# A change to a kernel

A Trainium2 kernel in Tile for eight cores. Each change is traced through the code before it is run; then its result is given, and at the end why.

## The inputs

From the reference program:

~~~python
D_MODEL = 1024
BATCH = 1
SEQ = 512
DEPTH = 2
GRID_W = 64
CTX_LEN = 256
HEAD_DIM = 64
N_HEADS_A = 8
N_KV_A = 2
N_HEADS_B = 8
N_HEADS_C = 8
N_KV_C = 2
MIX_WIDTH = HEAD_DIM * (N_HEADS_A + N_HEADS_B + N_HEADS_C)
Q_BLOCK = 128
NB_ROWS = 8
NB_COLS = 16
WINDOW = 128
ROPE_THETA = 10000.0
EPS = 1e-6
IN_SIZES = (
    N_HEADS_A * HEAD_DIM, N_KV_A * HEAD_DIM, N_KV_A * HEAD_DIM,
    N_HEADS_B * HEAD_DIM, N_HEADS_B * HEAD_DIM, N_HEADS_B * HEAD_DIM,
    N_HEADS_C * HEAD_DIM, N_KV_C * HEAD_DIM, N_KV_C * HEAD_DIM,
    MIX_WIDTH,
)
IN_WIDTH = sum(IN_SIZES)
kernel_name = "hybrid_parallel_groups_flow_backbone"
_drawn_inputs = setup_float32
def setup_float32(seed: int = 0) -> dict:
    key = jax.random.key(0)
    ks = jax.random.split(key, 14)
    f32 = jnp.float32
    n_rel = (2 * NB_ROWS - 1, 2 * NB_COLS - 1)
    return {
        "x": jax.random.normal(ks[0], (BATCH, SEQ, D_MODEL), f32),
        "c": jax.random.normal(ks[1], (BATCH, D_MODEL), f32),
        "ctx": jax.random.normal(ks[2], (BATCH, CTX_LEN, D_MODEL), f32),
        "c_ctx": jax.random.normal(ks[3], (D_MODEL,), f32),
        "norm_w": 1.0 + 0.05 * jax.random.normal(ks[4], (DEPTH, D_MODEL), f32),
        "ada_w": jax.random.normal(ks[5], (DEPTH, D_MODEL, 3 * D_MODEL), f32) * D_MODEL ** -0.5,
        "ada_b": 0.02 * jax.random.normal(ks[6], (DEPTH, 3 * D_MODEL), f32),
        "w_in": jax.random.normal(ks[7], (DEPTH, D_MODEL, IN_WIDTH), f32) * D_MODEL ** -0.5,
        "w_out": jax.random.normal(ks[8], (DEPTH, MIX_WIDTH, D_MODEL), f32) * MIX_WIDTH ** -0.5,
        "q_norm_a": 1.0 + 0.05 * jax.random.normal(ks[9], (DEPTH, HEAD_DIM), f32),
        "k_norm_a": 1.0 + 0.05 * jax.random.normal(ks[10], (DEPTH, HEAD_DIM), f32),
        "rpb_b": 0.1 * jax.random.normal(ks[11], (DEPTH, N_HEADS_B) + n_rel, f32),
        "sink_c": 0.5 * jax.random.normal(ks[12], (DEPTH, N_HEADS_C), f32),
        "final_norm_w": 1.0 + 0.05 * jax.random.normal(ks[13], (D_MODEL,), f32),
    }
def setup_float32(seed=0):
    import zlib
    import numpy as np
    out = dict(_drawn_inputs(seed))
    spreads = {}
    factors = {'norm_w': 2.723,
     'ada_b': 2.702,
     'q_norm_a': 8.0,
     'k_norm_a': 8.0,
     'rpb_b': 8.0,
     'sink_c': 64.0}
    for name, (base, spread) in spreads.items():
        noise = np.random.default_rng([zlib.crc32(name.encode()), seed]).standard_normal(out[name].shape)
        drawn = base * np.exp(spread * noise) if base else spread * noise
        out[name] = __import__('jax').numpy.asarray(drawn.astype(out[name].dtype))
    for name, factor in factors.items():
        out[name] = (out[name] * factor).astype(out[name].dtype)
    return out
def setup_inputs():
    return {k: jnp.asarray(v).astype(jnp.bfloat16) for k, v in setup_float32(0).items()}
~~~

## The kernel

This version passes the check below. Parts that the changes do not touch are left out, as marked.

~~~python
import numpy as np
from concourse import mybir
import concourse.bass as bass
A = mybir.AluOpType
F = mybir.ActivationFunctionType
X = mybir.AxisListType.X
bf = mybir.dt.bfloat16
f16 = mybir.dt.float16
f32 = mybir.dt.float32
CORES = ("core_a", "core_b", "hbm")
G8 = [list(range(8))]
NEG = -1.0e30
# ... lines 13 to 21 left out
def _consts():
# ... lines 23 to 39 left out
    S = np.concatenate([-sin, sin], 1).reshape(4, 128, 64).transpose(1, 0, 2)
# ... lines 41 to 59 left out
class Plan:
    LAT = 200.0
    SAME = {"PE": 0.0, "DVE": 130.0, "ACT": 190.0, "POOL": 100.0, "X": 0.0}
# ... lines 63 to 65 left out
    def add(self, eng, dur, fn, r=(), w=(), at=0.0, fill=False):
        if fill:
            self.fills[len(self.tasks)] = dur if eng == "ANY" else {eng: dur}
            dur = 0.0
        self.tasks.append((eng, float(dur), fn, tuple(r), tuple(w), float(at)))
    def run(self):
# ... lines 72 to 74 left out
        for i, (eng, dur, fn, r, w, at) in enumerate(self.tasks):
            for k in r:
                deps[i] |= set(wr.get(k, ())[-1:])
                rd.setdefault(k, []).append(i)
            for k in w:
                deps[i] |= set(wr.get(k, ())[-1:]) | set(rd.get(k, ()))
                wr.setdefault(k, []).append(i)
# ... lines 82 to 84 left out
        for i in range(n):
            for d in deps[i]:
                succ[d].append(i)
# ... lines 88 to 95 left out
        for i, t in enumerate(self.tasks):
            for k in t[3] + t[4]:
                b = _buf(k)
                if b is not None:
                    bufs[i].add(b)
                    users.setdefault(b, []).append(i)
# ... lines 102 to 119 left out
        while left:
            best, seen = None, []
            for i in left:
# ... lines 123 to 129 left out
                seen.append((st, i))
# ... lines 131 to 144 left out
            for b in bufs[i]:
                if b not in alloc:
                    alloc.add(b)
                    order.setdefault(b.tag, []).append(b)
        used = {}
        for i in sorted(self.fills):
            best = None
            for eng, dur in self.fills[i].items():
                need = dur + 100.0 if eng == "POOL" else 0.55 * dur
# ... lines 154 to 164 left out
        for i in sorted(range(n), key=lambda i: (start[i], i)):
            if self.tasks[i][0] == "ANY":
# ... lines 167 to 170 left out
def kernel(tc, ins, outs):
# ... lines 172 to 175 left out
    d_cs = nc.inline_tensor(cs_np.astype(mybir.dt.np(f16)), name="c_cs")
    d_own = nc.inline_tensor(own_np, name="c_own")
    pools = []
    def pool(**kw):
        p = tc.sbuf_pool(**kw)
        pools.append(p)
# ... lines 182 to 190 left out
    V, S, P, T, D = nc.vector, nc.scalar, nc.gpsimd, nc.tensor, nc.sync
    def after(inst, dep):
        tc.add_manual_dep(inst.ins, dep.ins.name, mybir.DependencyInfo(mybir.DependencyClass.Sync, mybir.DependencyReason.DATA), reason="order")
# ... lines 194 to 196 left out
    S.dma_start(out=cc2[:, 0, :], in_=ins["c"][0].rearrange("(p c) -> p c", p=128))
    D.dma_start(out=cc2[:, 1, :], in_=ins["c_ctx"][:].rearrange("(p c) -> p c", p=128))
    xl = cst.tile([96, 1024], bf, name="xl", tag="xl")
    D.dma_start(out=xl[0:64, :], in_=ins["x"][0])
    D.dma_start(out=xl[64:96, :], in_=ins["ctx"][0])
    idb = cst.tile([128, 128], bf, name="idb")
    ada = [cst.tile([128, 8, 384], bf, name="ada0", tag="ada")]
    D.dma_start(out=ada[0][:], in_=ins["ada_w"][0].rearrange("(p c) n -> p c n", p=128))
    S.dma_start(out=idb[:], in_=d_eye[:])
    S.activation(dum[:, 0:1], dum[:, 1:2], F.Tanh)
    nb = cst.tile([28, 128], bf, name="nb")
    D.dma_start(out=nb[0:16, :], in_=ins["norm_w"][:, :].rearrange("l (c p) -> (l c) p", p=128))
    D.dma_start(out=nb[16:22, :], in_=ins["ada_b"][:, :].rearrange("l (j p) -> (l j) p", p=128))
    wqk = cst.tile([128, 2, 2, 64], bf, name="wqk")
    for i, k in enumerate(("q_norm_a", "k_norm_a")):
        P.dma_start(out=wqk[:, :, i, :], in_=ins[k][:, :].rearrange("(o l) d -> o l d", o=1).broadcast_to([128, 2, 64]))
# ... lines 213 to 215 left out
    pid = D.partition_id()
    W = [cst.tile([128, 8, 1024], bf, name=f"W{l}", tag=f"w{l}") for l in range(2)]
    def load_w(l, part):
        src = ins["w_in"][l].rearrange("(c p) n -> p c n", p=128)
        r64 = pid * 64
        offs = [r64 + o for o in (0, 2304, 768, 1280, 1792, 3072, 4096, 3584)]
        return [D.dma_start(out=W[l][:, :, 64 * i:64 * i + 64], in_=src[:, :, bass.ds(offs[i], 64)]) for i in part]
    def load_kv(l):
        src = ins["w_in"][l].rearrange("(c p) n -> p c n", p=128)
        return [D.dma_start(out=W[l][:, :, 512 + 256 * i:768 + 256 * i], in_=src[:, :, o:o + 256]) for i, o in enumerate((512, 2816))]
    TK = cst.tile([96, 2, 2, 64], f32, name="TK")
    load_kv(0)
    for l in range(2):
        D.dma_start(out=stg[0:1, l, 48:513], in_=ins["rpb_b"][l, 0].rearrange("(o d) j -> o (d j)", o=1))
# ... lines 230 to 233 left out
    snk = cst.tile([128, 2], bf, name="snk")
    def loads_after_mod(dep):
        ds = [D.dma_start(out=TK[:, :, 1, :], in_=d_own[bass.ds(pid * 96, 96), :].rearrange("t (q d) -> t q d", q=2))]
        ds += load_w(0, range(4))
        ds.append(D.dma_start(out=d_stg[:, :].rearrange("(o l) j -> o l j", o=1), in_=stg[:]))
        for d in ds:
            after(d, dep)
    def loads_after_hx(dep):
        ds = [D.dma_start(out=cs[:].rearrange("p a b c -> p (a b c)"), in_=d_cs[:])]
# ... lines 243 to 249 stand in the diff
        ds += load_bias(1)
        ds += load_kv(1)
        ds += load_w(1, range(8))
        for d in ds:
            after(d, dep)
    HB = [[cst.tile([128, 14, 64], bf, name=f"HB{l}{q}", tag=("hb1" if q else f"hb0{l}")) for q in range(2)] for l in range(1)]
    BT = [cst.tile([128, 14, 64], bf, name=f"BT{l}") for l in range(2)]
    def load_bias(l):
        ds = []
        if l == 1:
            HB.append([cst.tile([128, 14, 64], bf, name=f"HB{l}{q}", tag=("hb1" if q else f"hb0{l}")) for q in range(2)])
        for q in range(2):
            for h in range(2):
                d0 = (1 - h) if q == 0 else h
                v = d_stg[l]
                src = bass.AP(v.tensor, v.offset + 31 * d0, [(1, 64), (31, 14), (1, 64)])
                ds.append(D.dma_start(out=HB[l][q][64 * h:64 * h + 64, :, :], in_=src))
        return ds
    def mask_q(l):
        P.tensor_tensor(HB[l][0][:], HB[l][0][:], mq.unsqueeze(1).broadcast_to([128, 14, 64]), A.add)
    def mask_t(l):
        P.tensor_tensor(BT[l][:], HB[l][1][:, ::-1, ::-1], mtr.unsqueeze(1).broadcast_to([128, 14, 64]), A.add)
    WO = [cst.tile([128, 3, 4, 1024], bf, name=f"WO{l}", tag=f"wo{l}") for l in range(2)]
    def load_wo(l):
        w = ins["w_out"][l]
        return [D.dma_start(out=WO[l][:, i], in_=w[512 * i:512 * i + 512, :].rearrange("(p d) n -> p d n", p=128)) for i in (1, 0, 2)]
    mhalf = cst.tile([128, 4], f32, name="mhalf")
    P.memset(mhalf[:], -0.5)
    onesb = cst.tile([128, 128], bf, name="onesb")
    P.memset(onesb[:], 1.0)
    epsc = cst.tile([128, 1], f32, name="epsc")
    P.memset(epsc[:], 1e-6)
# ... lines 282 to 287 stand in the diff
    idh = cst.tile([128, 128], f16, name="idh")
    nbT = cst.tile([128, 22], f32, name="nbT")
    modall = [cst.tile([128, 8, 3, 2], f32, name=f"modall{l}") for l in range(2)]
    sx = [cst.tile([128, 8, 2], f32, name=f"sx{l}") for l in range(2)]
    def mod_mm(l, pm):
        for j in range(3):
            for c in range(8):
                T.matmul(pm[:, 4 * j:4 * j + 4], lhsT=ada[l][:, c, 128 * j:128 * j + 128], rhs=ch[:, c, :], start=(c == 0), stop=(c == 7))
    def mod_sum(l, pm, m1, m2):
        pmv = pm[:, 0:12].rearrange("p (j e v) -> p j e v", j=3, e=2)
        V.tensor_tensor(m1[:], pmv[:, :, 0, :], nbT[:, 16 + 3 * l:19 + 3 * l].unsqueeze(2).broadcast_to([128, 3, 2]), A.add)
        return V.tensor_tensor(m2[:], pmv[:, :, 1, :], m1[:], A.add)
    def mod_scale(l):
        ma = modall[l][:].rearrange("p r j v -> p (r j) v")
        return V.scalar_tensor_tensor(sx[l][:], ma[:, 8:16, :], 1.0, nbT[:, 8 * l:8 * l + 8].unsqueeze(2).broadcast_to([128, 8, 2]), A.add, A.mult)
    CW = cst.tile([128, 4, 2, 64], f32, name="CW")
    SW = cst.tile([128, 4, 2, 64], f32, name="SW")
    wq32 = cst.tile([128, 2, 2, 64], f32, name="wq32")
    def rope_a(l, E, part):
        if part == 0:
            E.tensor_tensor(CW[:, :, 0, :], cs[:, 0], wq32[:, l, 0, :].unsqueeze(1).broadcast_to([128, 4, 64]), A.mult)
        if part == 1:
            for a, b in ((0, 32), (32, 0)):
                E.tensor_tensor(SW[:, :, 0, a:a + 32], cs[:, 1, :, a:a + 32], wq32[:, l, 0, b:b + 32].unsqueeze(1).broadcast_to([128, 4, 32]), A.mult)
        if part == 2:
            E.tensor_copy(CW[:, :, 1, :], cs[:, 0])
            E.tensor_copy(SW[:, :, 1, :], cs[:, 1])
    def rope_k(l, E):
        E.tensor_tensor(TK[:, 0, 0, :], TK[:, 0, 1, :], wq32[0:96, l, 1, :], A.mult)
        for a, b in ((0, 32), (32, 0)):
            E.tensor_tensor(TK[:, 1, 0, a:a + 32], TK[:, 1, 1, a:a + 32], wq32[0:96, l, 1, b:b + 32], A.mult)
# ... lines 319 to 325 left out
    sd = cst.tile([128, 96], f32, name="sd")
# ... lines 327 to 333 left out
    RX = cst.tile([128, 2, 8, 64], f16, name="RX", tag="stg")
# ... lines 335 to 346 left out
    def bc(ap, shape):
        return ap.broadcast_to(shape)
# ... lines 349 to 353 left out
    def h4(hf):
        return slice(4 * hf, 4 * hf + 4)
    def table(add, func, r, w):
        add("ACT", 1400, lambda: S.activation(dum[:, 0:1], dum[:, 1:2], func), r, w)
    def inv_rms(add, v, r):
        sl = (xx, cx)[v]
        n = sl.stop - sl.start
        pr = psum("one")
        def mm():
            for c in range(8):
                T.matmul(pr()[:, 0:n], lhsT=onesb[:], rhs=sqt[:, c, sl], start=(c == 0), stop=(c == 7))
        add("PE", 300, mm, r, [pr, ("pr", v)])
        add("ACT", 145 + 0.83 * n, lambda: S.activation(sd[:, sl], pr()[:, 0:n], F.Sqrt, bias=epsc[:]), [pr, "sqrt"], [("sd", v)])
        add("DVE", 65 + 6.3 * n, lambda: V.reciprocal(rsb[:, sl], sd[:, sl]), [("sd", v)], [("rs", v)])
    def warm(add, n, r, tag="pp"):
        pw = psum(tag)
        def mm():
            for _ in range(n):
                T.matmul(pw()[:], lhsT=onesb[:], rhs=onesb[:].unsqueeze(1).broadcast_to([128, 4, 128]), start=True, stop=True)
        add("PE", 265 * n, mm, r, [pw])
    def start_plan(cc):
        pl = Plan()
        add = pl.add
# ... lines 377 to 379 left out
        for k, t in (("cc2", 2300), ("idb", 3400), ("ada", 6450), ("nb", 6600), ("xl", 3900), ("wqk", 6600), ("cs", 0)):
            add("X", 0, None, [], [k], at=t)
        add("ACT", 110, lambda: S.activation(sg[:], cc2[:], F.Tanh, scale=0.5), ["cc2"], ["sg"])
        table(add, F.Sqrt, ["sg"], ["sqrt"])
        add("DVE", 85, lambda: V.scalar_tensor_tensor(cf[:], sg[:], 1.0, cc2[:], A.add, A.mult), ["sg", "cc2"], ["cf"])
        add("DVE", 77, lambda: V.tensor_scalar(cf2[:], cf[:], 0.5, 0.0, A.mult, A.add), ["cf"], ["cf2"])
        add("DVE", 77, lambda: V.tensor_copy(ch[:, :, 0:2].rearrange("p c v -> p v c"), cf2[:]), ["cf2"], ["ch0"])
        add("DVE", 85, lambda: V.tensor_tensor(ch[:, :, 2:4].rearrange("p c v -> p v c"), cf2[:], ch[:, :, 0:2].rearrange("p c v -> p v c"), A.subtract), ["ch0"], ["ch"])
        pt = psum("one", bf, [128, 1024])
        add("PE", 20, lambda: T.transpose(pt()[:, 0:22], nb[0:22, :], idb[0:22, 0:22]), ["nb", "idb"], [pt])
        add("DVE", 88, lambda: V.tensor_copy(nbT[:], pt()[:, 0:22]), [pt], ["nbT"])
        pm = psum("one")
        m1, m2 = wrk.tile([128, 3, 2], f32, name="m1", bufs=1), cst.tile([128, 3, 2], f32, name="m2_0")
        add("PE", 620, lambda: mod_mm(0, pm()), ["ada", "ch"], [pm])
        add("DVE", 280, lambda: loads_after_mod(mod_sum(0, pm(), m1, m2)), [pm, "nbT"], ["m2"])
        def send_mod():
            cc.remote_dma_broadcast_einops(modall[0][:], m2[:], remote_sem=cc.sems[0], repeat="R p j v -> S p R j v")
            cc.wait_inc(cc.sems[0], 16, acquire=[modall[0][:]])
        add("POOL", 60, send_mod, ["m2"], ["tm"])
# ... lines 399 to 401 left out
        for hf in range(2):
            def tr(hf=hf):
                for c in range(4):
                    T.transpose(px[hf]()[:, c, :], xl[:, 512 * hf + 128 * c:512 * hf + 128 * c + 128], idb[0:96, 0:96])
            add("PE", 330, tr, ["xl", "idb"], [px[hf]])
            add("ACT", 412, lambda hf=hf: S.activation(sqt[:, h4(hf), :], px[hf]()[:], F.Square, scale=1.0 / 32), [px[hf]], [("sq", hf)])
            add("DVE", 465, lambda hf=hf: V.tensor_copy(XT[:, h4(hf), :], px[hf]()[:]), [px[hf]], [("X", hf), (px[hf], "e")])
        for v in (1, 0):
            inv_rms(add, v, [("sq", 0), ("sq", 1)])
        ma = modall[0][:].rearrange("p r j v -> p (r j) v")
        tmp = sbuf("scr", 3, [128, 8, 96], f32)
        tmp2 = sbuf("scr", 3, [128, 8, 96], f32)
        xs = [("X", 0), ("X", 1)]
        add("DVE", 332, lambda: V.tensor_tensor(tmp()[:, :, cx], XT[:, :, cx], bc(rsb[:, cx].unsqueeze(1), [128, 8, 32]), A.mult), xs + [("rs", 1)], [(tmp, 1)])
        add("DVE", 602, lambda: V.tensor_tensor(tmp()[:, :, xx], XT[:, :, xx], bc(rsb[:, xx].unsqueeze(1), [128, 8, 64]), A.mult), xs + [("rs", 0)], [(tmp, 0)])
        add("DVE", 332, lambda: V.tensor_tensor(tmp2()[:, :, cx], tmp()[:, :, cx], bc(sx[0][:, :, 1:2], [128, 8, 32]), A.mult), [(tmp, 1), "sx"], [(tmp2, 1)])
        add("DVE", 335, lambda: V.tensor_tensor(hTc[:], tmp2()[:, :, cx], bc(ma[:, 0:8, 1:2], [128, 8, 32]), A.add), [(tmp2, 1)], ["hTc"])
        for c in range(8):
            if c < 4:
                add("ACT", 333, lambda c=c: S.activation(hTx[:, c, :], tmp()[:, c, xx], F.Identity, bias=ma[:, c, 0:1], scale=sx[0][:, c, 0:1]), [(tmp, 0), "sx"], [("hTx", c)])
            else:
                add("DVE", 223, lambda c=c: V.tensor_scalar(hTx[:, c, :], tmp()[:, c, xx], sx[0][:, c, 0:1], ma[:, c, 0:1], A.mult, A.add), [(tmp, 0), "sx"], [("hTx", c)])
        def send(i, dst, src):
            cc.remote_dma_broadcast_einops(dst[:], src[:], remote_sem=cc.sems[i], repeat="R p c t -> S p c R t")
            cc.wait_inc(cc.sems[i], 16, acquire=[dst[:]])
        hx = [("hTx", c) for c in range(8)]
        add("POOL", 60, lambda: send(1, HC, hTc), ["hTc"], ["HC"])
# ... lines 429 to 435 stand in the diff
        add("X", 0, None, [], ["tk"], at=10200)
        add("DVE", 260, lambda: rope_k(0, V), ["wq32", "tk"], ["TK"])
        add("DVE", 110, lambda: V.tensor_copy(idh[:], idb[:]), ["idb"] + hx, ["idh"])
        warm(add, 2, [px[1]], "s")
        warm(add, 1, [("pr", 0)], "s")
        warm(add, 9, [("pr", 0), pm], "s")
        return pl
    blk = {}
    def open_block(bufs, sems):
        blk["cm"] = tc.collective(replica_groups=G8, shared_outs=bufs, sems=sems)
# ... lines 446 to 452 stand in the diff
        w = 96 if full else 64
        hc, hx, vgw, late = (3900, 7500, 10800, 15500) if full else (700, 4400, 0, 0)
        qk, sbs = {}, {}
        def project(t, p, a, n, cb=None):
            first = None
            for c in range(8):
                m = T.matmul(p()[:, 0:n], lhsT=ht(t, c), rhs=W[l][:, c, a:a + n], start=(c == 0), stop=(c == 7))
# ... lines 460 to 462 left out
        def kv_own():
# ... lines 464 to 467 left out
            def part(k):
                return pk()[0:96, :].rearrange("p (s k g d) -> p s k g d", s=2, k=2, g=2)[:, :, k]
            scr = sbuf("scr", 3, [96, 3, 2, 2, 64], f32)
            def sbk():
                return scr()[:, 0]
            def m1():
                return scr()[:, 1]
            def m2():
                return scr()[:, 2]
            sq = sbuf("sqk", 1, [96, 2, 64], f32)
            ss = sbuf("ssk", 1, [96, 2], f32)
            rs = sbuf("rsk", 1, [96, 2], f32)
            kst = sbuf("kst", 1, [96, 2, 2, 64], f16)
            vst = sbuf("vst", 1, [96, 2, 2, 64], f16)
            add("PE", 2200, mm, [], [pk])
            add("ACT", 264, lambda: S.copy(sbk(), part(0)), [pk], [(scr, "b"), (pk, "e")])
            add("ACT", 200, lambda: S.activation(sq()[:], sbk()[:, 0], F.Square, scale=0.125), [(scr, "b")], [sq])
# ... lines 485 to 499 stand in the diff
                pt = psum("s", f16, [128, 2, 96])
                def tr(st=st, pt=pt):
                    for g in range(2):
                        T.transpose(pt()[:, g, :], st()[:, g].rearrange("p s d -> p (s d)"), idh[0:96, 0:96])
                def out(g, k, pt, E):
                    E(SKV[:, 4 * g:4 * g + 4, k, :], bc(pt()[:, g, :].unsqueeze(1), [128, 4, 96]))
                add("PE", 150, tr, keys, [pt])
                add("ACT", 371, lambda k=k, pt=pt: out(0, k, pt, S.copy), [pt], [("SKV", k, 0), (pt, "e")])
                add("DVE", 470, lambda k=k, pt=pt: out(1, k, pt, V.tensor_copy), [pt], [("SKV", k, 1), (pt, "e")])
            def send():
                cc = blk["cc"]
                for i, (dst, sl) in enumerate(((RX, xx), (RC, cx))):
                    cc.remote_dma_broadcast_einops(dst[:], SKV[:, :, :, sl], remote_sem=cc.sems[4 - l + i], rearrange="R p S k t -> S p k R t")
                for i, dst in enumerate((RX, RC)):
                    cc.wait_inc(cc.sems[4 - l + i], 16, acquire=[dst[:]])
            add("POOL", 60, send, [("SKV", k, g) for k in range(2) for g in range(2)], ["TKV"])
# ... lines 516 to 522 stand in the diff
                for t in range(6):
                    i = RX[:, 1, 2 * t:2 * t + 2, :] if t < 4 else RC[:, 1, 4 * t - 16:4 * t - 12, :]
                    T.transpose(pt2()[:, t, :], i.rearrange("p r t -> p (r t)"), idh[:])
            def vac(E, t):
                E(V1[l][:, t, 0:2, 0:64], pt2()[:, t, :].rearrange("p t (h d) -> p t h d", h=2))
            add("PE", 420, tr2, ["RKV"], [pt2])
            add("DVE", 470, lambda: vac(V.tensor_copy, slice(0, 3)), [pt2], [("VAC", 0), (pt2, "e")])
# ... lines 530 to 545 left out
        def qk_post(j):
            t0 = 2 * j
            q, sb = qk[j], sbs[j]
            sq = sbuf("sq", 1, [128, 2, 64], f32)
            ss = sbuf("ssa", 3, [128, 2], f32)
            rs = sbuf("rsa", 3, [128, 2], f32)
            m1 = sbuf("rm1", 2, [128, 2, 2, 64], f32)
            both = [(sb, 0), (sb, 1)]
            add("ACT", 200, lambda: S.activation(sq()[:], sb()[:, :, 0, :], F.Square, scale=0.125), both, [sq])
            def red():
                V.tensor_reduce(ss()[:], sq()[:], axis=X, op=A.add)
                V.tensor_scalar(ss()[:], ss()[:], 1e-6, 0.0, A.add, A.add)
            add("DVE", 400, red, [sq], [ss])
            add("POOL", 664, lambda: P.tensor_tensor(rs()[:], ss()[:], mhalf[:, 0:2], A.pow), [ss], [rs])
            if t0 < 4:
                m2 = sbuf("rm2", 2, [128, 2, 2, 64], f32)
                def swap():
                    for a, b in ((0, 32), (32, 0)):
                        P.tensor_tensor(m2()[:].rearrange("p t h d -> p (t h) d")[:, :, a:a + 32],
                                        sb()[:].rearrange("p t h d -> p (t h) d")[:, :, b:b + 32],
                                        SW[:, t0:t0 + 2].rearrange("p t h d -> p (t h) d")[:, :, a:a + 32], A.mult)
                add("POOL", 830, swap, both + ["SW"], [m2])
                add("DVE", 335, lambda: V.tensor_tensor(m1()[:], sb()[:], CW[:, t0:t0 + 2], A.mult), both + ["CW"], [m1])
                add("DVE", 202, lambda: V.tensor_tensor(m1()[:, :, 0, :], m1()[:, :, 0, :], m2()[:, :, 0, :], A.add), [m2], [m1])
                add("POOL", 420, lambda: P.tensor_tensor(q()[:, :, 1, :], m1()[:, :, 1, :], m2()[:, :, 1, :], A.add), [m1, m2], [(q, "C", 0), (q, "C", 1)])
            else:
                add("POOL", 410, lambda: P.tensor_tensor(m1()[:, :, 0, :], sb()[:, :, 0, :], bc(wq32[:, l, 0, :].unsqueeze(1), [128, 2, 64]), A.mult), both, [m1])
            add("DVE", 202, lambda: V.tensor_tensor(q()[:, :, 0, :], m1()[:, :, 0, :], bc(rs()[:].unsqueeze(2), [128, 2, 64]), A.mult), [m1, rs], [(q, "A")])
        def qk_tr(j, nq, b):
# ... lines 575 to 584 left out
            if nq == 1:
                add("ACT", 264, lambda: S.copy(KT[0:64, 2, tk], ptq()[0:64, :]), [ptq], [("KT", 2, j)])
                return
            h = 2 if b else 0
            add("DVE", 198, lambda: V.tensor_scalar(QT[0:64, h, tk], ptq()[0:64, :], 0.125, 0.0, A.mult, A.add), [ptq], [("QT", h, j), (ptq, "e")])
            if b:
                add("ACT", 264, lambda: S.copy(KT[0:64, 2, tk], ptq()[64:128, :]), [ptq], [("KT", 2, j), (ptq, "e")])
            else:
                add("ACT", 264, lambda: S.activation(QT[0:64, 1, tk], ptq()[64:128, :], F.Copy, scale=0.125), [ptq], [("QT", 1, j), (ptq, "e")])
        def v_post(t, p, a):
            add("ACT", 104, lambda: S.copy(V1[l][:, t, 2, 0:64], p()[:, a:a + 64]), [p], [("V", t)])
        def vg(t):
# ... lines 597 to 603 stand in the diff
            return [("QT", h, 0), ("QT", h, 1)]
        def all_k(h):
            return [("KT", h, 0), ("KT", h, 1)]
        def s_ctx(h, t):
            s = psum("s", f32, [128, 2, 256])
            def mm():
                for i in range(2):
                    T.matmul(s()[:, i, :], lhsT=QT[:, h, 128 * (t + i):128 * (t + i) + 128], rhs=KT[:, h, 512:768], start=True, stop=True)
            add("PE", 240, mm, [("QR", h), ("QT", h, t // 2), ("KT", h, 2)], [s])
            add("DVE", 598, lambda: V.tensor_reduce(mc[l][h][:, t:t + 2], s()[:], axis=X, op=A.max, negate=True), [s], [("mc", h, t)])
        def s_pass(h, t):
# ... lines 615 to 617 left out
            def mm():
                q = QT[:, h, 128 * t:128 * t + 128]
                T.matmul(s()[:, 0:n], lhsT=q, rhs=KT[:, h, 128 * lo:128 * hi], start=True, stop=(h == 0))
# ... lines 621 to 628 left out
            add("PE", (240, 260, 460)[h], mm, [("QR", h), ("QT", h, t // 2)] + all_k(h) + (["biasq"] if h == 2 else []), [s])
            add("DVE", 65 + 1.04 * n, lambda: V.tensor_reduce(mt[l][h][:, t:t + 1], s()[:, 0:n], axis=X, op=A.max, negate=True), [s], [("mt", h, t)])
        def rows(h, t0, n, key):
            pr = psum("one")
            def mm():
                for i in range(n):
                    T.matmul(pr()[0:65, 128 * i:128 * i + 128], lhsT=Mz[h][:, t0 + i, :], rhs=idh[:], start=True, stop=True)
            add("PE", 60 * n, mm, [("Mz", h, t0)], [pr])
            add("ACT", 51 + 107 * n, lambda: S.copy(QT[64:65, h, 128 * t0:128 * (t0 + n)], pr()[64:65, 0:128 * n]), [pr], [key])
        def s_end(h):
            r = [("mt", h, t) for t in range(4)] + [("mc", h, 0), ("mc", h, 2)]
            if h == 1:
                add("DVE", 130, lambda: V.scalar_tensor_tensor(Mz[1][:, 0:4, 64], mt[l][1][:, 0:4], nsnk[:, l:l + 1], mc[l][1][:], A.min, A.min), r + ["snk"], [("Mz", h, 0)])
            else:
                add("DVE", 130, lambda: V.tensor_tensor(Mz[h][:, 0:4, 64], mt[l][h][:, 0:4], mc[l][h][:], A.min), r, [("Mz", h, 0)])
            rows(h, 0, 4, ("QR", h))
        def st_pass(h, k, PT):
# ... lines 646 to 649 left out
            def mm():
                T.matmul(s()[:, 0:n], lhsT=KT[:, h, 128 * k:128 * k + 128], rhs=QT[:, h, 128 * lo:128 * hi], start=True, stop=not masked)
# ... lines 652 to 659 left out
            add("PE", 460 if h == 2 and k < 4 else 250, mm, [("QR", h), ("KT", h, k // 2)] + all_q(h) + (["biast"] if h == 2 else []), [s])
            add("ACT", 51 + 0.83 * n, lambda: S.activation(PT()[:, k, 128 * lo:128 * hi], s()[:, 0:n], F.Exp), [s], [(PT, k)])
# ... lines 662 to 664 left out
        def normalise(h, y):
            rec = sbuf("rec", 3, [128, 2, 3], f32)
            yg = sbuf("yg", 2, [128, 2, 3, 64], f32)
            if h == 1:
                es = sbuf("es", 2, [128, 2, 3], f32)
                es1.append(es)
                dn = sbuf("dn", 2, [128, 2, 3], f32)
                add("ACT", 190, lambda: S.activation(es()[:, :, 0:2], Mz[1][:, 0:4, 64].rearrange("p (a b) -> p a b", a=2), F.Exp, bias=sinkf[:, l:l + 1]), [("Mz", 1, 0), "snk"], [(es, 0)])
                if full:
                    add("ACT", 190, lambda: S.activation(es()[:, :, 2], Mz[1][:, 4:6, 64], F.Exp, bias=sinkf[:, l:l + 1]), [("Mz", 1, 4), "snk"], [(es, 1)])
                add("DVE", 75, lambda: V.scalar_tensor_tensor(dn()[:, :, 0:nb], es()[:, :, 0:nb], 2.0, y()[:, :, :, 64], A.mult, A.add), [y, (es, 0), (es, 1)], [dn])
                add("DVE", 100, lambda: V.reciprocal(rec()[:, :, 0:nb], dn()[:, :, 0:nb]), [dn], [rec])
            else:
                add("DVE", 100, lambda: V.reciprocal(rec()[:, :, 0:nb], y()[:, :, :, 64]), [y], [rec])
            add("DVE", 65 + 67 * nt, lambda: V.tensor_tensor(yg()[:, :, 0:nb, :], y()[:, :, :, 0:64], gt[:, :, 0:nb, 64 * h:64 * h + 64], A.mult), [y] + [("gt", t) for t in range(nt)], [yg])
            for a in range(2):
                add("DVE", 65 + 67 * nb, lambda a=a: V.tensor_tensor(U16[:, a, 0:nb, h, :], yg()[:, a, 0:nb, :], bc(rec()[:, a, 0:nb].unsqueeze(2), [128, nb, 64]), A.mult), [yg, rec], [("U", h, a)])
# ... lines 682 to 688 left out
        def ctx_scores(h, PC):
            s = psum("s", f32, [128, 2, 256])
            def mm1():
                for t in range(2):
                    T.matmul(s()[:, t, :], lhsT=QT[:, h, 512 + 128 * t:640 + 128 * t], rhs=KT[:, h, 512:768], start=True, stop=True)
# ... lines 694 to 699 left out
            add("PE", 240, mm1, [("QRc", h), ("QT", h, 2), ("KT", h, 2)], [s])
            add("DVE", 860 if h == 1 else 598, mx, [s] + (["snk"] if h == 1 else []), [("Mz", h, 4)])
            rows(h, 4, 2, ("QRc", h))
            s2 = psum("st", f32, [128, 2, 256])
            def mm2():
                for i in range(2):
                    T.matmul(s2()[:, i, :], lhsT=KT[:, h, 512 + 128 * i:640 + 128 * i], rhs=QT[:, h, 512:768], start=True, stop=True)
            add("PE", 240, mm2, [("QRc", h), ("QT", h, 2), ("KT", h, 2)], [s2])
            add("ACT", 478, lambda: S.activation(PC()[:], s2()[:], F.Exp), [s2], [PC])
# ... lines 709 to 714 left out
        def send_u(h):
# ... lines 716 to 725 left out
                    add("DVE", 65 + 2.1 * w, lambda pu=pu: V.tensor_copy(SU[h][:, 4:8, 0:w], pu()[:, :, 0:w]), [pu], [("SU", h, 1)])
# ... lines 727 to 730 left out
            add("POOL", 60, send, [("SU", h, 0), ("SU", h, 1)], [("TU", h)])
            add("X", 1300, None, [("TU", h)], [("RU", h)])
        po = [psum("pp", f32, [128, 4, 96] if full else None) for _ in range(2 if full else 1)]
        def out_mm(h, hf, start, stop):
            i = (0, 2, 1)[h]
            def mm():
                if full:
                    for c in range(4):
                        n = 512 * hf + 128 * c
                        for d in range(4):
                            T.matmul(po[hf]()[:, c, :], lhsT=WO[0][:, i, d, n:n + 128], rhs=RU[h][:, d, :], start=(start and c == 0 and d == 0), stop=(stop and c == 3 and d == 3))
                else:
                    for d in range(4):
                        for k in range(2):
                            T.matmul(po[0]()[64 * k:64 * k + 64, :], lhsT=RU[h][:, d, 0:64], rhs=WOg[:, i, d, 512 * k:512 * k + 512], start=False, stop=(stop and d == 3))
            add("PE", 700 if full else 1080, mm, [("RU", h), "wo"] + ([] if full else [("wg", i, k, d) for d in range(4) for k in range(2)]), [po[hf]])
        if not full:
            add("POOL", 1400, lambda: P.memset(QT[64:65, :, 0:512], 0.0), [], [("QR", h) for h in range(3)])
        kv_own()
        if full:
            add("X", 0, None, [], ["cs"], at=7900)
# ... lines 752 to 758 stand in the diff
        for t in (4, 5, 0, 1, 2, 3):
            p = psum("pp")
            nq = 2 if full or t < 4 else 1
            a, n = (0, 256) if nq == 2 else (192, 128)
            add("PE", 4.15 * n, lambda t=t, p=p, a=a, n=n: project(t, p, a, n, on_first if t == 4 else None), [("ht", t)], [p])
            qk_evac(t, p, nq)
# ... lines 765 to 768 left out
        if full:
            add("X", 0, None, [], ["hb0"], at=12600)
            add("X", 0, None, [], ["hb1_"], at=13900)
            add("POOL", 1830, lambda: mask_q(0), ["hb0"], ["biasq"])
            add("POOL", 1830, lambda: mask_t(0), ["hb1_"], ["biast"])
# ... lines 774 to 778 left out
        if full:
            def sinks():
                V.tensor_scalar(nsnk[:], snk[:], -1.0, 0.0, A.mult, A.add)
                V.tensor_copy(sinkf[:], snk[:])
            add("X", 0, None, [], ["snk0"], at=late)
            add("DVE", 130, sinks, ["snk0"], ["snk"])
# ... lines 785 to 803 left out
        if full:
            pm = psum("one")
            m1, m2 = wrk.tile([128, 3, 2], f32, name="m1", bufs=1), cst.tile([128, 3, 2], f32, name="m2_1")
            add("X", 0, None, [], ["ada1"], at=16000)
            add("PE", 750, lambda: mod_mm(1, pm()), ["ada1"], [pm])
            add("DVE", 300, lambda: mod_sum(1, pm(), m1, m2), [pm], ["m2"])
            def send_mod():
                cc = blk["cc"]
                cc.remote_dma_broadcast_einops(modall[1][:], m2[:], remote_sem=cc.sems[3], repeat="R p j v -> S p R j v")
                cc.wait_inc(cc.sems[3], 16, acquire=[modall[1][:]])
            add("POOL", 60, send_mod, ["m2"], ["tm"])
            add("X", 1700, None, ["tm"], ["modall1"])
            add("DVE", 85, lambda: mod_scale(1), ["modall1"], ["sx1"])
            add("X", 0, None, [], ["hb1"], at=28000)
            add("POOL", 1650, lambda: mask_q(1), ["hb1"], ["biasq1"], fill=True)
            add("POOL", 1650, lambda: mask_t(1), ["hb1"], ["biast1"], fill=True)
            add("POOL", 2100, lambda: [rope_a(1, P, e) for e in range(2)] + [rope_k(1, P)], [], ["CW", "SW", "TK"], at=20000)
            def gate_row():
                D.dma_start(out=d_gate[:].rearrange("(c p) -> p c", p=128), in_=modall[1][:].rearrange("p r j v -> p (r j) v")[:, 16:24, 0])
                D.dma_start(out=gbc[:], in_=d_gate[:].rearrange("(o n) -> o n", o=1).broadcast_to([128, 1024]))
            add("X", 5000, gate_row, ["modall1"], ["gbc"])
            gb = sbuf("scr", 3, [128, 8, 96], f32)
            def gate_cols():
                ma = modall[0][:].rearrange("p r j v -> p (r j) v")
                P.tensor_copy(gb()[:, :, xx], bc(ma[:, 16:24, 0:1], [128, 8, 64]))
                P.tensor_copy(gb()[:, :, cx], bc(ma[:, 16:24, 1:2], [128, 8, 32]))
            add("POOL", 890, gate_cols, [], [gb], at=16000)
        else:
            res = [cst.tile([128, 8, 64], bf, name=f"res{i}") for i in range(2)]
            add("POOL", 520, lambda: P.tensor_copy(res[0][:], XT[:, :, xx]), [], ["r0"], at=17000)
            add("POOL", 1000, lambda: P.tensor_tensor(res[1][:], XT[:, :, xx], res[0][:], A.subtract), ["r0"], ["r1"])
            for j, i in enumerate((1, 0, 2)):
                for hf in range(2):
                    for d in range(4):
                        n = slice(512 * hf, 512 * hf + 512)
                        add("ANY", {"POOL": 1150.0, "DVE": 600.0}, lambda e, i=i, d=d, n=n: (P if e == "POOL" else V).tensor_tensor(WOg[:, i, d, n], WO[1][:, i, d, n], gbc[:, n], A.mult), [], [("wg", i, hf, d)], at=9000 + 4000 * j, fill=True)
            def residual():
                for c in range(4):
                    for k in range(2):
                        for hf in range(2):
                            T.matmul(po[0]()[64 * hf:64 * hf + 64, 128 * c:128 * c + 128], lhsT=res[k][:, 4 * hf + c, :], rhs=idb[:], start=(c == 0 and k == 0), stop=False)
            add("PE", 550, residual, ["r0", "r1"] + [("V", t) for t in range(4)] + [("gt", t) for t in range(4)], [po[0]])
        add("X", 0, None, [], ["wo"], at=20000 if full else 16000)
        for h in heads:
            for hf in range(2 if full else 1):
                out_mm(h, hf, h == heads[0], h == heads[2])
        if full:
            table(add, F.Sqrt, last + [("SU", 1, 0)], ["sqrt"])
            ma = modall[1][:].rearrange("p r j v -> p (r j) v")
            tmp = sbuf("scr", 3, [128, 8, 96], f32)
            tmp2 = sbuf("scr", 3, [128, 8, 96], f32)
            for v, sl in ((1, cx), (0, xx)):
                wd = sl.stop - sl.start
                for hf in range(2):
                    add("DVE", 65 + 4.2 * wd, lambda hf=hf, sl=sl: V.tensor_tensor(tmp2()[:, h4(hf), sl], po[hf]()[:, :, sl], gb()[:, h4(hf), sl], A.mult), [po[hf], gb], [(tmp2, v, hf)])
                parts = [slice(0, 8)] if v else [h4(0), h4(1)]
                for k, c in enumerate(parts):
                    n = c.stop - c.start
                    src = [(tmp2, v, 0), (tmp2, v, 1)] if v else [(tmp2, v, k)]
                    add("DVE", 65 + 1.04 * n * wd, lambda c=c, sl=sl: V.tensor_tensor(XT[:, c, sl], tmp2()[:, c, sl], XT[:, c, sl], A.add), src, [("X", v, k)])
                    add("ACT", 95 + 0.83 * n * wd, lambda c=c, sl=sl: S.activation(sqt[:, c, sl], XT[:, c, sl], F.Square, scale=1.0 / 32), [("X", v, k)], [("sq", v, k)])
                inv_rms(add, v, [("sq", v, k) for k in range(len(parts))])
            add("DVE", 332, lambda: V.tensor_tensor(tmp()[:, :, cx], XT[:, :, cx], bc(sx[1][:, :, 1:2], [128, 8, 32]), A.mult), [("X", 1, 0), "sx1"], [(tmp, 1)])
            add("DVE", 332, lambda: V.tensor_tensor(tmp()[:, :, cx], tmp()[:, :, cx], bc(rsb[:, cx].unsqueeze(1), [128, 8, 32]), A.mult), [("rs", 1)], [(tmp, 1)])
            add("DVE", 335, lambda: V.tensor_tensor(hTc[:], tmp()[:, :, cx], bc(ma[:, 0:8, 1:2], [128, 8, 32]), A.add), [(tmp, 1)], ["hTc"])
# ... lines 869 to 875 left out
            add("POOL", 100, switch, ["tm"] + [("TU", h) for h in range(3)], ["hblk"])
            add("POOL", 60, lambda: send_hx(0, HC, hTc), ["hTc", "hblk"], ["HC"])
            add("X", 6500, None, ["HC"], ["end"])
            for hf in range(2):
                add("DVE", 331, lambda hf=hf: V.tensor_tensor(tmp()[:, h4(hf), xx], XT[:, h4(hf), xx], bc(rsb[:, xx].unsqueeze(1), [128, 4, 64]), A.mult), [("rs", 0), ("X", 0, hf)], [(tmp, 0, hf)])
            for c in (0, 4, 3, 7, 1, 5, 2, 6):
                r = [(tmp, 0, c // 4), "sx1"]
                if c in (3, 7):
                    add("POOL", 300, lambda c=c: P.tensor_scalar(hTx[:, c, :], tmp()[:, c, xx], sx[1][:, c, 0:1], ma[:, c, 0:1], A.mult, A.add), r, [("hTx", c)])
                elif c < 4:
                    add("ACT", 333, lambda c=c: S.activation(hTx[:, c, :], tmp()[:, c, xx], F.Identity, bias=ma[:, c, 0:1], scale=sx[1][:, c, 0:1]), r, [("hTx", c)])
                else:
                    add("DVE", 223, lambda c=c: V.tensor_scalar(hTx[:, c, :], tmp()[:, c, xx], sx[1][:, c, 0:1], ma[:, c, 0:1], A.mult, A.add), r, [("hTx", c)])
            hx_ = [("hTx", c) for c in range(8)]
            warm(add, 4, [po[1]], "st")
            warm(add, 3, [("pr", 1)], "st")
# ... lines 892 to 898 stand in the diff
            add("POOL", 120, lambda: P.tensor_copy(fold[:, 64:128], fold[:, 0:64]), ["fold0"], ["fold"])
            fz = sbuf("scr", 3, [128, 512], f32)
            pt = psum("one")
            add("ACT", 615, lambda: S.activation(sqt[:].rearrange("p c t -> p (c t)")[:, 0:512], po[0]()[:], F.Square, scale=1.0 / 32, accum_out=ssx[:, 0:1]), [po[0]], ["ss", (po[0], "s")])
            add("DVE", 602, lambda: V.tensor_tensor(fz()[:], po[0]()[:], fw[:], A.mult), [po[0], (po[0], "s")], [fz])
            add("PE", 100, lambda: T.matmul(pt()[:, 0:1], lhsT=fold[:], rhs=ssx[:, 0:1], start=True, stop=True), ["ss", "fold"], [pt])
            add("ACT", 150, lambda: S.activation(ssx[:, 1:2], pt()[:, 0:1], F.Sqrt, bias=epsc[:]), [pt, "sqrt"], ["sd"])
            add("DVE", 75, lambda: V.reciprocal(ssx[:, 2:3], ssx[:, 1:2]), ["sd"], ["rs"])
            add("ACT", 350, lambda: S.activation(fin[:, 0:256], fz()[:, 0:256], F.Copy, scale=ssx[:, 2:3]), [fz, "rs"], ["f0"])
            add("DVE", 230, lambda: V.tensor_scalar(fin[:, 256:512], fz()[:, 256:512], ssx[:, 2:3], 0.0, A.mult, A.add), [fz, "rs"], ["f1"])
        return pl
    P.memset(KT[64:65, :, :], 1.0)
    for l in range(2):
        P.memset(V1[l][:, :, :, 64:65], 2.0)
    d_gate = nc.dram_tensor("d_gate", [1024], f32)
    gbc = cst.tile([128, 1024], f32, name="gbc")
    WOg = WO[1][:].bitcast(f16)
    fin = cst.tile([128, 512], bf, name="fin")
    fw = cst.tile([128, 512], bf, name="fw")
    def loads_layer1(first):
        for d in load_wo(1):
            after(d, first)
        for hf in range(2):
            after(D.dma_start(out=fw[64 * hf:64 * hf + 64, :], in_=ins["final_norm_w"][512 * hf:512 * hf + 512].rearrange("(o n) -> o n", o=1).broadcast_to([64, 512])), first)
    E = mybir.EngineType
    with tc.manual_schedule(engines={E.PE, E.Activation, E.DVE, E.Pool}):
        with tc.collective(replica_groups=G8, shared_outs=[modall[0][:], HC[:], HX[:]], sems=3) as cc:
# ... lines 926 to 932 stand in the diff
        for q in range(2):
            cc.remote_dma_broadcast_einops(allf[q][:], fin[:, 256 * q:256 * q + 256], remote_sem=cc.sems[q], repeat="R p f -> S p R f")
        for q in range(2):
            cc.wait_inc(cc.sems[q], 16, acquire=[allf[q][:]])
    for q in range(2):
        for hf in range(2):
            n = slice(512 * hf + 256 * q, 512 * hf + 256 * q + 256)
            (D, S)[hf].dma_start(out=outs[0][0].rearrange("(r t) n -> t r n", r=8)[:, :, n], in_=allf[q][64 * hf:64 * hf + 64])
# ... lines 941 to 943 left out
~~~

## The check

Each version is built for the chip and then run in the instruction-level simulator with its race detector on. The run must end, and the outputs must be finite and agree with the reference within bounds. A version can fail by a data race, a semaphore race, a deadlock, NaN or inf, wrong values, a read of memory that it has not written, or a refusal by the build. The simulator fills memory that was never written with NaN and refuses most reads of bytes that still belong to an earlier tile. Tile gives a tile its slot at its first write; tiles of one tag take their slots in the order in which the code first writes them, while other ready work may be reordered; a deadlock over slots is found when the kernel is built.

## Change 1, to the kernel above

~~~diff
--- before.py
+++ after.py
@@ -243,7 +243,10 @@
         ds += load_w(0, range(4, 8))
         ds.append(D.dma_start(out=smallc[:], in_=d_small[:]))
         ds += load_bias(0)
-        ds.append(D.dma_start(out=snk[:], in_=ins["sink_c"][:, :].rearrange("l o -> o l").broadcast_to([128, 2])))
+        for d in ds:
+            after(d, dep)
+    def loads_after_kv(dep):
+        ds = [D.dma_start(out=snk[:], in_=ins["sink_c"][:, :].rearrange("l o -> o l").broadcast_to([128, 2]))]
         ada.append(cst.tile([128, 8, 384], bf, name="ada1", tag="ada"))
         ds.append(D.dma_start(out=ada[1][:], in_=ins["ada_w"][1].rearrange("(p c) n -> p c n", p=128)))
         ds += load_wo(0)
@@ -282,6 +285,7 @@
     KT = cst.tile([128, 3, 768], f16, name="KT")
     QT = cst.tile([128, 3, 768], f16, name="QT")
     V.memset(KT[64:128], 0.0)
+    V.memset(QT[64:128], 0.0)
     Mz = [cst.tile([128, 6, 65], f16, name=f"Mz{h}") for h in range(3)]
     V1 = [cst.tile([128, 6, 3, 65], f16, name=f"V1{l}") for l in range(2)]
     ch = cst.tile([128, 8, 4], f16, name="ch")
@@ -429,7 +433,6 @@
         add("POOL", 60, lambda: send(2, HX, hTx), hx + ["HC"], ["HX"])
         add("X", 4500, None, ["HC"], ["end"])
         add("X", 1500, None, ["HX"], ["end2"])
-        table(add, F.Exp, [("sd", 0), ("sd", 1)] + hx[0:4], ["exp"])
         g = hx + ["wqk"]
         add("POOL", 1060, lambda: [P.memset(m[:], 0.0) for m in Mz], [], ["Mz"])
         add("DVE", 202, lambda: V.tensor_copy(wq32[:], wqk[:]), ["wqk"] + hx, ["wq32"])
@@ -446,7 +449,7 @@
         blk["cc"] = blk["cm"].__enter__()
     def close_block():
         blk.pop("cm").__exit__(None, None, None)
-    def layer_plan(l, on_first):
+    def layer_plan(l, on_first, on_kv):
         pl = Plan()
         add = pl.add
         full = l == 0
@@ -485,15 +488,16 @@
             add("DVE", 335, lambda: V.tensor_copy(vst()[:].rearrange("p g s d -> p s g d"), part(1)), [pk], [vst, (pk, "e")])
             def red():
                 V.tensor_reduce(ss()[:], sq()[:], axis=X, op=A.add)
-                V.tensor_scalar(ss()[:], ss()[:], 1e-6, 0.0, A.add, A.add)
-            add("DVE", 400, red, [sq], [ss])
-            add("POOL", 664, lambda: P.tensor_tensor(rs()[:], ss()[:], mhalf[0:96, 0:2], A.pow), [ss], [rs])
+            add("DVE", 202, red, [sq], [ss])
+            add("ACT", 150, lambda: S.activation(rs()[:], ss()[:], F.Sqrt, bias=epsc[0:96]), [ss], [(rs, 0)])
+            table(add, F.Exp, [(rs, 0)], ["exp"])
+            add("DVE", 75, lambda: V.reciprocal(rs()[:], rs()[:]), [(rs, 0)], [rs])
             def swap():
                 for a, b in ((0, 32), (32, 0)):
                     V.tensor_tensor(m2()[:, :, :, a:a + 32], sbk()[:, :, :, b:b + 32], bc(TK[:, 1, :, a:a + 32].unsqueeze(2), [96, 2, 2, 32]), A.mult)
             add("DVE", 335, lambda: V.tensor_tensor(m1(), sbk(), bc(TK[:, 0].unsqueeze(2), [96, 2, 2, 64]), A.mult), [(scr, "b"), "TK"], [(scr, "m1")])
             add("DVE", 404, swap, [(scr, "b"), "TK"], [(scr, "m2")])
-            add("POOL", 420, lambda: P.tensor_tensor(kst()[:, :, 1, :], m1()[:, 1], m2()[:, 1], A.add), [(scr, "m1"), (scr, "m2")], [(kst, 1)])
+            add("DVE", 202, lambda: V.tensor_tensor(kst()[:, :, 1, :], m1()[:, 1], m2()[:, 1], A.add), [(scr, "m1"), (scr, "m2")], [(kst, 1)])
             add("DVE", 202, lambda: V.tensor_tensor(m1()[:, 0], m1()[:, 0], m2()[:, 0], A.add), [(scr, "m1"), (scr, "m2")], [(scr, "a")])
             add("DVE", 202, lambda: V.tensor_tensor(kst()[:, :, 0, :], m1()[:, 0], bc(rs()[:].unsqueeze(2), [96, 2, 64]), A.mult), [(scr, "a"), rs], [(kst, 0)])
             for k, (st, keys) in enumerate(((kst, [(kst, 0), (kst, 1)]), (vst, [vst]))):
@@ -516,7 +520,11 @@
             add("X", 2000, None, ["TKV"], ["RKV"])
             for h in range(2):
                 pr = slice(64 * h, 64 * h + 64)
-                add("DVE", 330, lambda h=h, pr=pr: V.tensor_copy(KT[0:64, h, 0:512], RX[pr, 0].rearrange("p r t -> p (r t)")), ["RKV"], [("KT", h, 0), ("KT", h, 1)])
+                def kc(h=h, pr=pr):
+                    i = V.tensor_copy(KT[0:64, h, 0:512], RX[pr, 0].rearrange("p r t -> p (r t)"))
+                    if h == 0:
+                        on_kv(i)
+                add("DVE", 330, kc, ["RKV"], [("KT", h, 0), ("KT", h, 1)])
                 add("ACT", 264, lambda h=h, pr=pr: S.copy(KT[0:64, h, 512:768], RC[pr, 0].rearrange("p r t -> p (r t)")), ["RKV"], [("KT", h, 2)])
             pt2 = psum("st", f16, [128, 6, 128])
             def tr2():
@@ -597,7 +605,7 @@
             p = psum("pp")
             th = sbuf("th", 2, [128, 192], f32)
             add("PE", 1060, lambda: project(t, p, 256, 256), [("ht", t), "wvg"], [p])
-            add("ACT", 211, lambda: S.activation(th()[:], p()[:, 64:256], F.Tanh, scale=0.5), [p], [th, (p, "e")])
+            add("ACT", 211, lambda: S.activation(th()[:], p()[:, 64:256], F.Tanh, scale=0.5), [p, "exp"], [th, (p, "e")])
             v_post(t, p, 0)
             add("DVE", 270, lambda: V.scalar_tensor_tensor(gt[:, pos(t)[0], pos(t)[1], :], th()[:], 1.0, p()[:, 64:256], A.add, A.mult), [p, th], [("gt", t), (p, "e")])
         def all_q(h):
@@ -752,7 +760,6 @@
             for e in range(3):
                 add("DVE", (335, 404, 404)[e], lambda e=e: rope_a(0, V, e), ["cs"], [("CW", e)])
             add("X", 0, None, [("CW", e) for e in range(3)], ["CW", "SW"])
-            add("DVE", 1207, lambda: V.memset(QT[64:128], 0.0), ["CW"], [("QR", h) for h in range(3)])
         add("X", 0, None, [], [("ht", 4), ("ht", 5)], at=hc)
         add("X", 0, None, [], [("ht", t) for t in range(4)], at=hx)
         add("X", 0, None, [], ["wvg"], at=vgw)
@@ -892,7 +899,6 @@
             warm(add, 7, [("pr", 0)])
             add("POOL", 60, lambda: send_hx(1, HX, hTx), hx_ + ["HC"], ["HX"])
             add("X", 3000, None, ["HX"], ["end2"])
-            table(add, F.Exp, [("sd", 0), ("sd", 1)] + hx_, ["exp"])
         else:
             table(add, F.Sqrt, [(PT, k) for k in range(6)] + [("SU", 1, 0), (es1[0], 0)], ["sqrt"])
             add("POOL", 150, lambda: P.tensor_tensor(fold[:, 0:64], idb[:, 0:64], idb[:, 64:128], A.add), [], ["fold0"], at=18000)
@@ -926,7 +932,7 @@
             start_plan(cc).run()
         for l in range(2):
             open_block([RU[h][:] for h in range(3)] + [RX[:], RC[:]] + ([modall[1][:]] if l == 0 else []), 6 - l)
-            layer_plan(l, loads_layer1 if l else loads_after_hx).run()
+            layer_plan(l, None if l else loads_after_hx, loads_layer1 if l else loads_after_kv).run()
             close_block()
     allf = [cst.tile([128, 8, 256], bf, name=f"allf{q}", tag=("wo0", "w0")[q]) for q in range(2)]
     with tc.collective(replica_groups=G8, shared_outs=[a[:] for a in allf], sems=2) as cc:
~~~

### Trace

**Step 1. The hunks, in order.**
- H1: `loads_after_hx` ends after `load_bias(0)`. A new `loads_after_kv(dep)` holds `snk`, `ada1`, `load_wo(0)`, the unchanged lines up to `load_bias(1)`, `load_kv(1)` and `load_w(1)`. Tags involved: `ada`, `wo0`, `hb1`, `hb01`, `w1`.
- H2: `V.memset(QT[64:128], 0.0)` in the setup.
- H3: the `F.Exp` table task leaves the start plan.
- H4: `layer_plan` gains `on_kv`.
- H5: in `kv_own`, `rs` becomes ACT Sqrt, Exp table, DVE reciprocal; the `(kst, 1)` add moves from POOL to DVE.
- H6: `kc` calls `on_kv(i)` for h == 0.
- H7: the Tanh in `vg` also reads key `"exp"`.
- H8: the in-plan memset of QT[64:128], which wrote keys `("QR", h)`, goes.
- H9: the Exp table at the end of layer 0 goes.
- H10: the call passes `None`/`loads_after_hx` as `on_first` and `loads_layer1`/`loads_after_kv` as `on_kv`.

**Step 2. H5, values.** `sq` is Square with scale 0.125, so each element is x²/64. `ss` sums 64 of them on axis X into [96, 2], which is the mean square. The old code added 1e-6 and raised to -0.5 through `mhalf`. The new code computes sqrt(ss + `epsc[0:96]`), with `P.memset(epsc[:], 1e-6)`, then `V.reciprocal`. It is the same quantity. The bias is [96, 1] fp32 at partition 0 against a [96, 2] operand at partition 0, which is legal. The Trainium skill calls the Rsqrt and Reciprocal activations inaccurate; here the reciprocal is VectorE's and Sqrt is the recommended form.

**Step 3. H5, order.** Could the K product read the square root instead of its inverse? Sqrt writes `(rs, 0)`. The reciprocal reads `(rs, 0)` and writes `rs`. The `(kst, 0)` task lists `rs`, so `deps[i] |= set(wr.get(k, ())[-1:])` picks the reciprocal. The table task only reads `(rs, 0)` as a key and touches `dum`. The in-place reciprocal has identical input and output addresses. Same-engine semaphores come from Tile. This closes at the `(kst, 0)` task's read list.

**Step 4. H5, `(kst, 1)` on DVE.** Inputs are `m1()[:, 1]` and `m2()[:, 1]`, each [96, 2, 64] fp32 in SBUF from partition 0, so no quadrant mismatch arises. The next DVE add rewrites `m1()[:, 0]` only, the other s half. The two do not overlap. The transpose for K lists both `(kst, 0)` and `(kst, 1)`.

**Step 5. H3, H7, H9: activation tables.** Could Tanh or Exp run on the Sqrt set? By the Trainium skill, a back-end pass puts a table load before every activation that needs one, so a badly placed `table` costs time only. Each plan writes `"exp"` inside `kv_own()`, placed before `vg` is used, so the dependency exists in both layers. No printed task in the start plan reads `"exp"`.

**Step 6. H2 and H8: the zero rows of QT.** Layer 0 reads QT on all 128 partitions: `lhsT=QT[:, h, ...]`. Partitions 0 to 63 come from `qk_tr`. Partitions 64 to 127 now come from the setup memset, 64 partitions from 64, all 3 × 768 columns. It is traced before the manual section, as KT's memset is, and QT's declaration stands just above it.

Does losing the writer of `("QR", h)` let `rows` overtake the first pass? `s_ctx` and `s_pass` list `("QR", h)` as a read. `s_end` writes it through `rows`, taking `set(rd.get(k, ()))`, so the row write follows those readers; it also needs `Mz`, computed from their maxima. Row 64 is zero during the maximum pass. Columns 512 to 767 are likewise zero until `rows(h, 4, 2, ("QRc", h))`. In layer 1 `P.memset(QT[64:65, :, 0:512], 0.0)` still writes `("QR", h)`; partitions 65 to 127 stay zero throughout.

**Step 7. H1 in layer 0: are loads traced before their readers?** Bodies run in order of planned start, so a reader planned before `kc` would precede its own load. `kc` follows the 2200 projection, the K chain, the send, and `add("X", 2000, None, ["TKV"], ["RKV"])`, roughly 8500 to 9500. The readers: `snk0` at 15500, `ada1` at 16000, `wo` at 20000, `hb1` at 28000. All are later by a wide margin. `cs` (7900), `hb0` (12600), `hb1_` (13900) and `smallc` remain in `loads_after_hx`, fired at the first projection.

**Step 8. H1: slot cycles.** HB[1][1] shares tag `hb1` with HB[0][1], whose reader `mask_t(0)` is planned at 13900, after `load_bias(1)` is traced. Can the SP queue block? HB[0][1]'s load is issued in the earlier group and does not depend on `kc`. Of loaded data, `mask_t(0)` needs only that load and `smallc`. The later write waits for it, and nothing that `mask_t(0)` needs sits behind that write. `kc` needs `RX`, whose `stg` slot is freed by the `d_stg` store in `loads_after_mod`, also ahead. No cycle appears. `ada1` reuses `ada`, freed by `mod_mm(0)` long before.

**Step 9. H10 in layer 1: `loads_layer1` now follows `kc`.** Readers of WO[1] are the `WOg` tasks, `at=9000 + 4000 * j`, with no read key tying them to the load. Is `kc` planned before 9000? By hand:
- Projection 0–2200; copy 2400–2664; Square to 3054; red near 3456; Sqrt near 3806; reciprocal near 4100; `(kst, 0)` near 4900.
- PE may hold tile 0's projection from about 4600 to 5662, so K's transpose ends near 5810.
- - The copies into SKV end near 6480; the send ends near 6740; RKV about 8740; `kc` near there or slightly past.

So the margin against 9000 is small, and may be negative. A `WOg` task traced first would read WO[1] unwritten. Two printed facts soften this: the task is `fill=True`, which needs a gap (`dur + 100.0` on POOL, `0.55 * dur` on DVE), and both engines carry `qk_post` work around then. The gap search and tie rules are left out, so the order cannot be closed from printed lines.

**Step 10. Correction to step 9's PE delay.** `succ` is built in `run`, which would serve a priority by remaining path, though its use is not printed. If the K chain gets priority, the transpose goes near 5100 and `kc` near 8200 to 8500, ahead of every fill. The 5662 figure is an upper estimate, not a finding.

**Step 11. H6 and H4, small checks.** `kc` binds `h` and `pr` as defaults, so each trip keeps its own. `i` is an instruction of the kind `after` uses. `on_first=None` in layer 1 matches what `project` already receives for t ≠ 4. `fw` is read only at the end of layer 1.

**Step 12. Exchange blocks.** Semaphore indices `4 - l + i` and counts of 16 are untouched, as are the acquires of RX and RC. `kc` reads RX after RKV as before. No wait was removed with H8.

**Step 13. Weighing.** Arithmetic, table keys, zero rows and slots all close. The riskiest new access is the `WOg` read of WO[1], now loaded only after `kc`. The lines that speak for it are `at=9000 + 4000 * j` with `fill=True`, against a `kc` estimated below or near 9000. No certain fault stands, so the forecast is a pass, with an unwritten WO[1] read as the main alternative.

Verdict before the run: it passes the check (chance of passing: 73 in 100).

### Result

The version read memory that it had not written, or went out of bounds.

~~~text
concourse.bass_interp.WorkerFailure: Worker process crashed during simulation: 1 (exit code 1), 2 (exit code 1), 3 (exit code 1), 4 (exit code 1), 5 (exit code 1), 6 (exit code 1), 8 (exit code 1)
Worker 1 raised RuntimeError: Attempt to read data for sbuf tensor WO1_141 (id: 25) accessed memory that's uninitialized
(The other workers' errors are in this exception's `raised`, and on stderr.)
~~~

## Trying a fix

Step 9 named this fault. The message's `WO1` is `WO[1]`, read by a `WOg` product that was traced before `kc` of layer 1 called `loads_layer1`. The products list no read key, so `at=9000` alone placed them; they must depend on a key that `kc` writes.

~~~diff
--- before.py
+++ after.py
@@ -844,5 +844,5 @@
                     for d in range(4):
                         n = slice(512 * hf, 512 * hf + 512)
-                        add("ANY", {"POOL": 1150.0, "DVE": 600.0}, lambda e, i=i, d=d, n=n: (P if e == "POOL" else V).tensor_tensor(WOg[:, i, d, n], WO[1][:, i, d, n], gbc[:, n], A.mult), [], [("wg", i, hf, d)], at=9000 + 4000 * j, fill=True)
+                        add("ANY", {"POOL": 1150.0, "DVE": 600.0}, lambda e, i=i, d=d, n=n: (P if e == "POOL" else V).tensor_tensor(WOg[:, i, d, n], WO[1][:, i, d, n], gbc[:, n], A.mult), [("KT", 0, 0)], [("wg", i, hf, d)], at=9000 + 4000 * j, fill=True)
             def residual():
                 for c in range(4):
~~~

`("KT", 0, 0)` is written only by `kc` with h == 0, added in `kv_own()` before the products, so all 24 of them plan after the call that traces the load. The left-out gap search likely honours dependencies, as `mask_q(1)` relies on it for `hb1`. Layer 0's new loads keep planned margins of 6000 or more. No tile is added; a regrouped plan or a hidden later fault remains possible. Chance of passing: 82 in 100.

The patched version passed the check.

The run confirms that the key closes the unwritten read; the patched version was not run on a chip. It cures the fault and keeps the change, but gives up any fill ahead of `kc`. "they must depend on a key that `kc` writes" is too strong: calling `load_wo(1)` from an earlier task would also mend it. That the gap search honours the key was a guess at left-out lines. Layer 0's planned margins hold no key, and no run tested them alone.

## Why change 1 failed

The rule is that Tile derives dependencies from trace order, so a read traced ahead of a load does not wait for its DMA; the load becomes a write after it. It comes from the code, the known ordering of Tile and the message.

Before the change the first projection, whose key `("ht", 4)` is planned at `hc` = 700, called `loads_layer1`, well ahead of every fill.

A chip would multiply stale SBUF bytes into `WOg`. `WOg` is `WO[1][:].bitcast(f16)`, the same bytes, so the load ordered behind the product would then write the unscaled bf16 weights over it, and `out_mm` would read them as f16: harm, by the code; not run.

The trace in hindsight. Step 9 reached the place: "A `WOg` task traced first would read WO[1] unwritten." Step 10 then played it down on an assumed priority ("If the K chain gets priority ... ahead of every fill"), and step 13 rested the pass on that estimate. The run shows that "ahead of every fill" did not hold: at least one fill was traced before the load. Step 9's own sum put `RKV` at about 8740 and `kc` there or slightly past, against 9000: a gap inside the error of a hand plan.

Step 7 closed layer 0 by planned times alone, the same weak ground with a wider margin; the patched version leaves those loads where the change put them, and passed. Step 9's remark that `fill=True` is one of two facts that "soften this" was also unsupported: `add` sets `dur = 0.0` for a fill, and the printed part of `run` only weighs a `need` per engine, which promises no delay past `kc`.

To carry over. When a hand-scheduled plan moves the call that traces a load into a later task, check that every reader of the loaded buffer is held behind that task, by a key which the task writes or through a chain of keys; a planned time such as `at=9000` with an empty read list only bounds the reader's own start and does not tie it to that task.
